# A change to a kernel

A Trainium2 kernel in raw Bass. Each change is traced through the code before it is run; then its result is given, and at the end why.

## The inputs

From the reference program:

~~~python
D_MODEL = 1024
BATCH = 1
SEQ = 256
DEPTH = 2
MEM_LEN = 256
HEAD_DIM = 64
ROPE_THETA = 10000.0
NORM_EPS = 1e-6
BLOCK = 128
SWA_HEADS = 8
SWA_KV_HEADS = 2
SWA_WINDOW = 128
MLA_HEADS = 8
MLA_Q_RANK = 384
MLA_KV_RANK = 256
MLA_NOPE_DIM = 64
MLA_ROPE_DIM = 32
MLA_V_DIM = 64
A_Q = SWA_HEADS * HEAD_DIM
A_KV = SWA_KV_HEADS * HEAD_DIM
EVEN_IN = A_Q + 2 * A_KV + MLA_Q_RANK + MLA_KV_RANK + MLA_ROPE_DIM
EVEN_SPLITS = [A_Q, A_Q + A_KV, A_Q + 2 * A_KV, A_Q + 2 * A_KV + MLA_Q_RANK,
               A_Q + 2 * A_KV + MLA_Q_RANK + MLA_KV_RANK]
EVEN_OUT = SWA_HEADS * HEAD_DIM + MLA_HEADS * MLA_V_DIM
DIL_HEADS = D_MODEL // HEAD_DIM
DIL_PATTERNS = ((128, 1), (512, 4), (2048, 16))
X_HEADS = 4
X_HEAD_DIM = 128
FFN_HIDDEN = -(-8 * D_MODEL // (3 * 256)) * 256
GRID_W = 64
CTX_LEN = 256
EPS = 1e-6
POOL_WINDOWS = (2, 4, 8, 16)
POOL_GROUPS = 4
POOL_GROUP_DIM = D_MODEL // 16
POOL_WIDTH = POOL_GROUPS * POOL_GROUP_DIM
SGU_CHUNK = 128
SGU_HEADS = 4
NA_KH = 8
def setup_inputs(seed=0):
    out = dict(first_inputs(seed))
    for name, value in second_inputs(seed + 1).items():
        if name != "x":
            out[name + "_2"] = value
    return out
def setup_inputs(seed=0):
    import zlib
    import numpy as np
    out = dict(_drawn_inputs(seed))
    spreads = {}
    factors = {'l0_mix_norm': 8.0,
     'l0_sinks': 7.463,
     'l0_q_norm': 8.0,
     'l0_kv_norm': 8.0,
     'l0_x_norm': 8.0,
     'l0_mem_norm': 8.0,
     'l0_ffn_norm': 6.231,
     'l1_mix_norm': 8.0,
     'l1_x_norm': 8.0,
     'l1_mem_norm': 8.0,
     'l1_ffn_norm': 6.571,
     'ctx_2': 21.48,
     'pool_scale_2': 2.708,
     'na_rpb_2': 7.528,
     'c_ctx_2': 8.0}
    for name, (base, spread) in spreads.items():
        noise = np.random.default_rng([zlib.crc32(name.encode()), seed]).standard_normal(out[name].shape)
        drawn = base * np.exp(spread * noise) if base else spread * noise
        out[name] = jnp.asarray(drawn.astype(out[name].dtype))
    for name, factor in factors.items():
        out[name] = (out[name] * factor).astype(out[name].dtype)
    return out
~~~

## The kernel

This version passes the check below. Parts that the changes do not touch are left out, as marked.

~~~python
from contextlib import ExitStack
import numpy as np
import concourse.bass as bass
from concourse import mybir
F32 = mybir.dt.float32
F32R = mybir.dt.float32r
I32 = mybir.dt.int32
ACT = mybir.ActivationFunctionType
ALU = mybir.AluOpType
AX = mybir.AxisListType
P = 128
D = 1024
KD = D // P
S = 256
NB = S // P
NEG = -1.0e30
# ... lines 17 to 20 left out
BANK = 512
SLOT = 2048
NRAW = 2
NSPLIT = 2
# ... lines 25 to 31 stand in the diff
VEC_A = [("l0_mix_norm", 8), ("l0_x_norm", 8), ("l0_mem_norm", 8), ("l0_ffn_norm", 8),
         ("l1_mix_norm", 8), ("l1_x_norm", 8), ("l1_mem_norm", 8), ("l1_ffn_norm", 8),
# ... lines 34 to 40 left out
        for name, rows in vecs:
# ... lines 42 to 45 left out
def constants():
    c = np.zeros((P, NCONST), np.float32)
    def put(name, a):
        lo, hi = CONST_COLS[name]
        c[:, lo:hi] = a
# ... lines 51 to 71 left out
    put("window", np.tile(np.where(inside, 0.0, NEG), (2, 4)))
# ... lines 73 to 79 left out
    put("sin_axial", np.sin(ang))
    inv32 = (np.float32(10000.0) ** (-np.arange(0, 64, 2, dtype=np.float32) / np.float32(64))).astype(np.float32)
    put("freq64", np.tile(inv32, 4)[:, None])
    inv16 = (np.float32(10000.0) ** (-np.arange(0, 32, 2, dtype=np.float32) / np.float32(32))).astype(np.float32)
# ... lines 84 to 89 stand in the diff
    d = q - np.arange(S)[None, :]
    causal = np.where(d >= 0, 0.0, NEG)
    swa = np.where((d >= 0) & (d <= 127), 0.0, NEG)
    n = np.zeros((S, S))
    for window, dil in ((128, 1), (512, 4), (2048, 16)):
# ... lines 95 to 107 left out
def build(nc, A, out):
    vcol = vec_columns()
    ctx = ExitStack()
    with ctx:
        def sb(name, shape, dt=F32):
            return ctx.enter_context(nc.sbuf_tensor(name, shape, dt))
        def sem(name):
            return ctx.enter_context(nc.semaphore(name))
# ... lines 116 to 118 left out
        RAW = sb("raw", [P, NRAW, SLOT])
        WH = sb("w_high", [P, NSPLIT, SLOT], F32R)
        WL = sb("w_low", [P, NSPLIT, SLOT], F32R)
        WK = sb("work", [P, 6400])
        BIAS = sb("bias", [P, NB, NA_H, S])
        MASK = sb("mask", [P, 3 * BANK])
        CST = sb("cst", [P, NCONST])
        ROPE = sb("rope", [P, 4, S])
        SM = sb("scores", [P, 3, BANK])
        PT = sb("probs_t", [P, 2, BANK])
        RSTD = sb("rstd", [P, 2 * S])
        TMP = sb("tmp", [P, 2, BANK])
        VEC = sb("vec", [P, 256])
        MODC = sb("mod", [P, 96, 2])
        MGAIN = sb("mgain", [P, 2, KD, 2])
        SILC = sb("silc", [P, KD, 32])
        SINK = sb("sink", [P, 2, SWA_H])
        STAT = sb("stat", [P, 3, 8])
        EPSC = sb("eps", [P, 1])
        SCRATCH = sb("scratch", [P, 16])
        BN = sb("bn", [P, 4, 10])
        PSACC = [ctx.enter_context(nc.psum_tensor(f"acc{i}", [P, BANK], F32)) for i in range(4)]
        PSS = [ctx.enter_context(nc.psum_tensor(f"pss{i}", [P, BANK], F32)) for i in range(2)]
        PST = ctx.enter_context(nc.psum_tensor("pst", [P, BANK], F32))
        PSO = ctx.enter_context(nc.psum_tensor("pso", [P, BANK], F32))
        SKEW = nc.dram_tensor("skew", [2, 120, 64, 127], F32, kind="Internal").ap()
        def const(name, rows=P):
            lo, hi = CONST_COLS[name]
            return CST[0:rows, lo:hi]
        ident, ones = const("ident"), const("ones")
# ... lines 149 to 161 left out
            def __init__(self, high, low):
                self.high, self.low = high, low
# ... lines 164 to 188 left out
        sq1 = wk(4352, KD, S)
        sq_x = view(BIAS, 0, (KD, S))
        sq2 = wk(0, KD, 2 * S)
# ... lines 192 to 203 left out
        ot = hr(0, 8, S)
# ... lines 205 to 209 left out
        order = []
        def kp(w):
            return w.rearrange("(k p) n -> p k n", p=P)
        def part(src, base, n, at=0):
# ... lines 214 to 216 left out
        def full(w, cols=256):
# ... lines 218 to 220 left out
        mod_units = [(l, c) for l in range(2) for c in range(0, 6 * D, 256)]
        mod_used, ahead = [], []
        def modulation(n):
            for l, c in mod_units[len(mod_used):len(mod_used) + n]:
                unit(part(kp(A["w_mod_2"][l])[:, :, c:c + 256], 0, 256), split=False)
                mod_used.append(1)
        SWA_LOTS, DIL_LOTS = 2, 1
        MODS = 8
        FFN_CHUNKS = [(0, 8), (8, 8), (16, 6)]
        ffn_turns = [("in", 0), ("in", 1), ("out", 0), ("in", 2), ("out", 1), ("out", 2)]
        def ffn2_turns(T):
            n = FFN2 // P * T // 2048
            turns = [("in", 0)]
            for c in range(n):
                turns += ([("in", c + 1)] if c + 1 < n else []) + [("out", c)]
            return turns
# ... lines 237 to 247 left out
        for l in range(2):
# ... lines 249 to 256 left out
            for kind, c in ffn_turns:
                first, tiles = FFN_CHUNKS[c]
# ... lines 259 to 266 left out
        for l in range(2):
# ... lines 268 to 279 left out
            for kind, c in ffn2_turns(T):
# ... lines 281 to 286 left out
                else:
                    cols = SLOT // tiles
                    for m in range(0, D, cols):
                        unit(part(kp(A["w_ff2_2"][l])[:, tiles * c:tiles * (c + 1), m:m + cols], 0, cols))
                        if l == 0 and m == 0:
# ... lines 292 to 298 stand in the diff
        for i, u in enumerate(order):
            if u[0]:
# ... lines 301 to 307 left out
        slot_of, landed, total = {}, {}, [0] * NRAW
# ... lines 309 to 319 left out
        swa_tasks = [two_blocks(halves(q_t(4, S), h, 0, S), swa_k[64 * (h % 2):64 * (h % 2) + 64, h // 4, :],
                                64 ** -0.5, swa, [va[:, b, 64 * (h // 4):64 * (h // 4) + 64] for b in range(NB)],
                                ot.tiles(h // 2, h // 2 + 1), 64, h, sink=h) for h in range(SWA_H)]
        mla_tasks = [two_blocks(mq[0:96, h, :], mk[0:96, h, :], 96 ** -0.5, causal,
                                [mv[:, b, 64 * h:64 * h + 64] for b in range(NB)],
                                ot.tiles(4 + h // 2, 5 + h // 2), 64, h) for h in range(MLA_H)]
        dil_tasks = [two_blocks(halves(q_t(8, S), h, 0, S), halves(k_t(8, S), h, 0, S), 64 ** -0.5, dil,
# ... lines 327 to 331 left out
        def na_tasks(l):
            T = 2 * S if l == 0 else S
            q, k = q_t(4, T), k_t(4, 2 * S)
            tasks = [dict(q=[halves(q, h, P * b, P * b + P)],
# ... lines 336 to 349 left out
        w_full = [sem(f"w_full{i}") for i in range(NRAW)]
        w_high = sem("w_high_done")
# ... lines 352 to 357 stand in the diff
        bias_done = sem("bias_done")
        phase = sem("phase")
# ... lines 360 to 367 left out
        s_free = sem("s_free")
# ... lines 369 to 376 left out
        o_free = sem("o_free")
# ... lines 378 to 385 left out
        out_sem = sem("out_sem")
        split_free = {}
# ... lines 388 to 393 stand in the diff
            return [list(range(i, min(i + per, m))) for i in range(0, m, per)]
# ... lines 395 to 409 left out
        sin_axial, cos_axial = table(const, "sin_axial"), table(const, "cos_axial")
# ... lines 411 to 419 left out
        FIRST = 4
# ... lines 421 to 427 stand in the diff
                fence(pe, st)
            def take(kt, n, base=0):
                s = st["split"]
                assert order[st["unit"]][0]
# ... lines 432 to 439 left out
            def bank():
                g = st["acc"]
                st["acc"] += 1
                if g >= 4:
                    pe.wait_ge(acc_free[g % 4], g // 4)
                return PSACC[g % 4]
# ... lines 446 to 456 left out
            def arriving(groups, ready):
                kt = len(groups[0][0][1])
                for k in range(kt):
                    need(ready(k))
                    for outs in groups:
# ... lines 462 to 466 left out
                        if k == kt - 1:
                            ins.then_inc(acc_full, 1)
            def groups_of(groups, ready):
                if ready is None:
                    for g in groups:
                        for dst, triples in g(bank()):
                            ins = product(dst, triples)
                        ins.then_inc(acc_full, 1)
# ... lines 475 to 494 left out
            def project(n, src, T=S, ready=None, m=2, kt=KD):
                for i in range(n):
                    turned(grid(take(kt, m * P), kt, m * P), [P * j for j in range(m)], src, kt, T,
                           ready=ready if i == 0 else None)
                    used()
            def values(n, src=None, blocks=(0, 1), ready=None):
                for i in range(n):
# ... lines 502 to 532 stand in the diff
                    st["sq"] += 1
                    pe.wait_ge(sq_done, st["sq"])
                    ins = mm(b[:, 0:T], ones, sq[:, k, 0:T], start=k == 0, stop=k == nt - 1)
                ins.then_inc(acc_full, 1)
            def copied(g):
                pe.wait_ge(acc_free[g % 4], g // 4 + 1)
            def rotate(raw, rot, name, g):
                copied(g)
                for r in raw:
                    rotated.setdefault(name, []).append(st["acc"])
                    st["rope"] += 1
                    b = bank()
                    p0, n = r.start_partition(), r.shape[0]
                    for j in range(r.shape[1]):
                        ins = mm(b[p0:p0 + n, S * j:S * j + S], rot[p0:p0 + n, p0:p0 + n], r[:, j, :],
# ... lines 548 to 555 stand in the diff
                def scores(i):
                    t = tasks[i - first]
                    if i >= 2:
                        pe.wait_ge(s_free, i - 1)
# ... lines 560 to 577 left out
                def output(i):
                    t = tasks[i - first]
                    pe.wait_ge(t_copied, i + 1)
                    if st["lot"] > 0 and (i == first or tasks[i - first - 1]["dst"] is not None):
                        pe.wait_ge(o_free, st["lot"])
# ... lines 583 to 588 left out
                    if t["dst"] is not None:
                        st["lot"] += 1
                        st["store"] += 1
                scores(first)
                scores(first + 1)
# ... lines 594 to 603 stand in the diff
                output(last - 1)
                st["task"] = last
            def by_tile(T):
                base, per = st["store"], BANK // T
                st["store"] += -(-KD // per)
                return lambda k: base + k // per + 1
            def turn_in(src):
                for j in range(4):
# ... lines 612 to 616 left out
                    ins.then_inc(acc_full, 1)
# ... lines 618 to 623 left out
            nc.tensor.transpose(b[:, 128:244], raw_vec[0:116, 1, :], ident[0:116, 0:116]).then_inc(acc_full, 1)
# ... lines 625 to 631 left out
            for l in range(2):
# ... lines 633 to 636 left out
                if l == 0:
# ... lines 638 to 646 left out
                    product(b[0:96, S:2 * S], [((wh[:, k, 64:160], wl[:, k, 64:160]),
                                                (AT[:, 0, k, 0:S], AT[:, 1, k, 0:S])) for k in range(KD)])\
                        .then_inc(acc_full, 1)
# ... lines 650 to 666 left out
                    for t in range(NB):
                        c = slice(P * t, P * t + P)
                        b = bank()
                        product(b[:].rearrange("p (h d) -> p h d", h=8),
                                [((ckvn.high[:, k, c], ckvn.low[:, k, c]), (heads(wh, k), heads(wl, k)))
                                 for k in range(2)]).then_inc(acc_full, 1)
                    used()
                    attention(swa_tasks + mla_tasks, SWA_LOTS)
                else:
                    for i in range(9):
# ... lines 677 to 680 left out
                        if i:
                            rotate(dil_raw[i - 1:i], const("rot64"), "dil", st["acc"] - 2 - (i > 1))
# ... lines 683 to 690 stand in the diff
                values(2, blocks=(2, 3))
                project(2, at_pair, ready=by_tile(S))
                attention(x_tasks)
                project(2, ot, m=4, kt=4, ready=by_head_tile(4))
# ... lines 695 to 710 left out
            for l in range(2):
# ... lines 712 to 721 left out
                ins.then_inc(acc_full, 1)
# ... lines 723 to 741 left out
                for s in range(T // S):
# ... lines 743 to 751 left out
                    ins.then_inc(acc_full, 1)
# ... lines 753 to 773 left out
                project(4, at_pair, T, ready=ready)
                mean_square(sq2 if T == 2 * S else sq1, KD, T)
# ... lines 776 to 787 stand in the diff
                            project(1, at_pair, T, ready=ready)
                            ready = None
                            step()
                        st["store"] += tiles * T // BANK
                        done[c] = st["store"]
                    else:
                        need(done[c])
                        cols = SLOT // tiles
                        for m in range(D // cols):
# ... lines 797 to 804 stand in the diff
                for j in range(2):
                    b = bank()
                    for k in range(4):
                        ins = nc.tensor.transpose(b[:, P * k:P * k + P], out_t[:, 4 * j + k, P * t:P * t + P], ident)
                    ins.then_inc(acc_full, 1)
            assert st["unit"] == len(order)
        @block.gpsimd
        def _(pool):
# ... lines 813 to 815 left out
            nc.gpsimd.memset(SILC[:], 0.0).then_inc(pad_zero, 1)
            def skew():
                pool.wait_ge(o_full, st["task"])
# ... lines 819 to 824 left out
                for i in range(16):
                    pool.wait_ge(w_low, ffn_split[0] + 2 * i)
                    l, j = i // 8, i % 8
                    src = bass.AP(tensor=WK[:].tensor, offset=127 * l, ap=[[6400, 120], [0, 8], [1, 127]])
                    pool.dma_start(SKEW[l][:, 8 * j:8 * j + 8, :], src).then_inc(skew_w, 16)
            def rope(raw, cosv, name):
                for g, r in zip(rotated[name], raw):
                    pool.wait_ge(acc_full, g + 1)
# ... lines 833 to 835 left out
            def attention(tasks):
                for t in tasks:
                    i = st["task"]
                    pool.wait_ge(inv_done, i + 1)
                    p = SM[:, i % 3, 0:S]
                    nc.gpsimd.tensor_scalar(p, p, STAT[:, i % 3, 6:7], None, ALU.mult).then_inc(p_done, 1)
                    st["task"] += 1
            def bias(l):
                if l == 0:
                    pool.wait_ge(skew_w, 16 * 18)
                for r in range(4):
                    for i in range(4):
                        src = bass.AP(tensor=SKEW.tensor, offset=(l * 120 + i + 7 - r) * 64 * 127 + 63,
                                      ap=[[126, 64], [15 * 64 * 127, NA_H], [1, 64]])
                        dst = BIAS[64 * (r % 2):64 * (r % 2) + 64, r // 2, :, 64 * i:64 * i + 64]
                        pool.dma_start(dst, src).then_inc(bias_in, 16)
# ... lines 852 to 855 left out
                nc.gpsimd.tensor_tensor(flat, flat, every, ALU.add).then_inc(bias_done, 1)
# ... lines 857 to 865 left out
            for l in range(2):
                if l:
                    pool.wait_ge(s_free, st["task"])
                nc.gpsimd.memset(wpool, 0.0).then_inc(pad_zero, 1)
                bias(l)
                rope(na_raw(2 * S if l == 0 else S), cos_axial, f"na{l}")
                attention(na_tasks(l))
            go()
# ... lines 874 to 880 stand in the diff
                     TMP[:, 0, 0:S].bitcast(I32)),
# ... lines 882 to 888 left out
                act.dma_start(dst, src).then_inc(done, 16)
            def bank():
                g = st["acc"]
                st["acc"] += 1
                act.wait_ge(acc_full, g + 1)
                return PSACC[g % 4], acc_free[g % 4]
            def split(n=1):
                for _ in range(n):
                    s = st["split"]
                    if s >= len(split_ids):
                        return
                    st["split"] += 1
                    u = split_ids[s]
                    act.wait_ge(w_full[slot_of[u]], landed[u])
                    if s >= NSPLIT:
                        act.wait_ge(*split_free[s - NSPLIT])
                    nw = order[u][1]
                    nc.scalar.activation(WH[:, s % NSPLIT, 0:nw], RAW[:, slot_of[u], 0:nw], ACT.Copy)\
                        .then_inc(w_high, 1)
            def copy_out(dst, src=lambda b: b[:, 0:BANK]):
                b, free = bank()
                nc.scalar.activation(dst, src(b), ACT.Copy).then_inc(free, 1)
# ... lines 911 to 913 left out
            def squares(src, sq, nt, T, res=False):
                nc.scalar.activation(SCRATCH[:, st["roots"]:st["roots"] + 1], EPSC[:], ACT.Sqrt)
                st["roots"] += 1
                for k in range(nt):
                    if res:
# ... lines 919 to 933 stand in the diff
                        for k in range(KD * i // n, KD * (i + 1) // n):
                            nc.scalar.activation(sq[:, k, 0:T], XC[:, k, 0:T], ACT.Square).then_inc(sq_done, 1)
                st["acc"] += n
            def root(nt, T, at=0):
                b, free = bank()
                nc.scalar.activation(RSTD[:, at:at + T], b[:, 0:T], ACT.Sqrt, scale=1.0 / (nt * P),
                                     bias=EPSC[:]).then_inc(free, 1)
            def tmp_like(i, d):
                return view(TMP, BANK * (i % 2), tuple(d.shape[1:]))
            def highs(dsts, ready=None):
                for d in dsts:
# ... lines 945 to 951 left out
                    nc.scalar.activation(d.high, tmp_like(i, d.high), ACT.Copy).then_inc(high_done, 1)
            def shifted_highs(l, which, T):
                k = 0
                for d in chunks(at_pair.tokens(0, T), KD, T):
# ... lines 956 to 960 left out
                    for j in range(d.high.shape[1]):
                        for s in range(T // S):
                            c, m = slice(S * s, S * s + S), 48 * l + 24 * which + k
                            ins = nc.scalar.activation(d.high[:, j, c], t[:, j, c], ACT.Identity,
                                                       bias=MODC[:, m, s:s + 1])
                        k += 1
                    ins.then_inc(high_done, 1)
# ... lines 968 to 975 stand in the diff
                        act.wait_ge(o_full, j - 1)
                    nc.scalar.activation(PT[:, j % 2, :], PST[:], ACT.Copy).then_inc(t_copied, 1)
                def output(j):
                    d = tasks[j - first]["dst"]
                    if d is not None:
                        st["lot"] += 1
                        highs([d], ready=(o_free, st["lot"]))
                for t in tasks:
                    i = st["task"]
                    act.wait_ge(max_done, i + 1)
                    n = BANK // t["nq"]
                    for j in range(t["nq"]):
                        s = SM[:, i % 3, n * j:n * j + n]
                        ins = nc.scalar.activation(s, s, ACT.Exp, bias=STAT[:, i % 3, j:j + 1],
                                                   accum_out=STAT[:, i % 3, 4 + j:5 + j])
                    if t["sink"] is not None:
                        ins = nc.scalar.activation(STAT[:, i % 3, 2:4], STAT[:, i % 3, 0:2], ACT.Exp,
                                                   bias=SINK[:, 0, t["sink"]:t["sink"] + 1])
# ... lines 994 to 1010 stand in the diff
                    copy_out(dst[:, 2 * j:2 * j + 2, :], shape2)
            act.wait_ge(pad_zero, 2)
            b, free = bank()
            nc.scalar.activation(VEC[:, 0:117], b[:, 0:117], ACT.Copy)
            nc.scalar.activation(VEC[:, 128:244], b[:, 128:244], ACT.Copy).then_inc(free, 1)
# ... lines 1016 to 1025 left out
            for l in range(2):
# ... lines 1027 to 1031 left out
                if l == 0:
# ... lines 1033 to 1039 left out
                    b, free = bank()
                    nc.scalar.activation(va, b[:, 0:S].rearrange("p (a n) -> p a n", a=2), ACT.Copy)
                    nc.scalar.activation(kr[:, 0, :], b[64:96, S:2 * S], ACT.Copy).then_inc(free, 1)
# ... lines 1043 to 1068 left out
                        copy_out(mk[0:64, 2 * i:2 * i + 2, :], lambda b: shape2(b)[0:64])
                    st["acc"] += 5
# ... lines 1071 to 1077 stand in the diff
                        copy_out(dst, shape2)
                        split()
                        st["acc"] += i > 0
                    for i in range(4):
# ... lines 1082 to 1093 stand in the diff
                st["res"] = first + st["res"]
                squares(XC, sq1, KD, S, res=True)
# ... lines 1096 to 1114 left out
                for kind, c in ffn_turns:
                    tiles = FFN_CHUNKS[c][1]
                    if kind == "in":
                        for m in range(0, tiles, 2):
                            b, free = bank()
# ... lines 1120 to 1122 left out
                            nc.scalar.activation(SM[:, i % 2, :], b[:], ACT.Silu).then_inc(free, 1)
# ... lines 1124 to 1136 left out
            for l in range(2):
# ... lines 1138 to 1190 left out
                for b3 in range(3):
                    for m in range(KD):
                        b, free = bank()
# ... lines 1194 to 1197 left out
                        nc.scalar.activation(SM[:, i % 2, 0:T], b[:, 0:T], ACT.Sigmoid).then_inc(free, 1)
# ... lines 1199 to 1202 left out
                residual_squares(4, sq2 if T == 2 * S else sq1, T)
                root(KD, T)
# ... lines 1205 to 1213 stand in the diff
                                if m or c or n[0]:
                                    act.wait_ge(stored, st["store"])
                                nc.scalar.activation(SM[:, i % 2, :], b[:], ACT.Relu).then_inc(relu_done, 1)
                                st["sig"] += 1
# ... lines 1218 to 1232 stand in the diff
                for j in range(2):
                    copy_out(out_nat[:, b, BANK * j:BANK * j + BANK])
# ... lines 1235 to 1240 left out
        def _(dve):
# ... lines 1242 to 1250 left out
            def bank():
                g = st["acc"]
                st["acc"] += 1
                dve.wait_ge(acc_full, g + 1)
                return PSACC[g % 4], acc_free[g % 4]
            def own(free):
                dve.wait_ge(free, (st["acc"] - 1) // 4 + 1)
            def split(n=1):
                for _ in range(n):
                    s = st["split"]
                    if s >= len(split_ids):
                        return
                    st["split"] += 1
                    u = split_ids[s]
                    dve.wait_ge(w_high, s + 1)
                    nw = order[u][1]
                    V.tensor_tensor(WL[:, s % NSPLIT, 0:nw], RAW[:, slot_of[u], 0:nw],
                                    WH[:, s % NSPLIT, 0:nw].bitcast(F32), ALU.subtract).then_inc(w_low, 1)
                    raw_free[u] = (w_low, s + 1)
# ... lines 1270 to 1339 left out
            def memory(l, lo=0, hi=4):
                gain = vcol[f"l{l}_mem_norm"]
                for n, d in list(enumerate(mem_chunks()))[lo:hi]:
                    i = room()
                    t = tmp_like(i, d.high)
                    for j in range(2):
                        k = 2 * n + j
                        ins = V.tensor_scalar(t[:, j, :], memn[:, k, :], VEC[:, gain + k:gain + k + 1], None, ALU.mult)
# ... lines 1348 to 1364 stand in the diff
                    ins.then_inc(rope_done, 1)
                    dve.wait_ge(rope_done, st["turned"])
                dve.wait_ge(stored, st["store"])
                for i, r in enumerate(raw):
                    b, free = bank()
# ... lines 1370 to 1373 left out
                    V.tensor_tensor(tmp, rot, sinv(r), ALU.mult).then_inc(free, 1)
# ... lines 1375 to 1383 left out
            def residual_bank(m, gate, T):
                b, free = bank()
                if gate is None:
                    dst = XC[:, m[0]:m[-1] + 1, 0:S]
                    V.tensor_tensor(dst, dst, b[:, 0:BANK].rearrange("p (a n) -> p a n", a=2), ALU.add)\
                        .then_inc(free, 1)
                else:
                    for j, k in enumerate(m):
                        for s in range(T // S):
                            c = slice(S * s, S * s + S)
                            ins = V.scalar_tensor_tensor(XC[:, k, c], b[:, T * j + S * s:T * j + S * s + S],
# ... lines 1395 to 1402 stand in the diff
                    sm = STAT[:, i % 3, 4:4 + t["nq"]]
                    if t["sink"] is not None:
                        link(V.tensor_tensor(sm, sm, STAT[:, i % 3, 2:4], ALU.add))
# ... lines 1406 to 1409 left out
                def output(i):
                    t = tasks[i - first]
                    if t["dst"] is not None:
                        dve.wait_ge(o_full, i + 1)
                        n = room()
                        V.tensor_copy(tmp_like(n, t["dst"].high), PSO[:, 0:S].rearrange("p (a n) -> p a n", a=1))\
                            .then_inc(o_free, 1)
                        pending.append((n, t["dst"], None))
                for t in tasks:
# ... lines 1419 to 1430 left out
                    ins.then_inc(s_free, 1)
                    dve.wait_ge(s_free, i + 1)
# ... lines 1433 to 1437 left out
                        ins = V.tensor_scalar(nmax, nmax, SINK[:, 1, h:h + 1], None, ALU.min)
# ... lines 1439 to 1449 stand in the diff
            dve.wait_ge(first_in, 16 * FIRST)
            posf, turns = SM[:, 1, 0:S], SM[:, 1, S:2 * S]
# ... lines 1452 to 1471 left out
            for l in range(2):
# ... lines 1473 to 1476 left out
                if l == 0:
# ... lines 1478 to 1489 left out
                    rope(swa_raw, sin64)
                    st["acc"] += 8
                    split(2)
# ... lines 1493 to 1499 stand in the diff
                        split()
                        if i:
# ... lines 1502 to 1513 stand in the diff
                split(4)
                st["acc"] += 3 + 2
                attention(x_tasks)
# ... lines 1517 to 1523 left out
                for kind, c in ffn_turns:
                    tiles = FFN_CHUNKS[c][1]
                    if kind == "in":
                        for m in range(0, tiles, 2):
# ... lines 1528 to 1531 left out
                            b, free = bank()
                            i = room()
                            d = hidden(c, S).tiles(m, m + 2)
                            V.tensor_tensor(TMP[:, i % 2, :], SM[:, st["sig"] % 2, :], b[:], ALU.mult).then_inc(free, 1)
# ... lines 1536 to 1547 left out
            for l in range(2):
# ... lines 1549 to 1580 left out
                for s in range(T // S):
                    b, free = bank()
# ... lines 1583 to 1598 left out
                for b3 in range(3):
                    for m in range(KD):
# ... lines 1601 to 1603 left out
                        b, free = bank()
# ... lines 1605 to 1608 left out
                        V.tensor_tensor(tmp if b3 else y, SM[:, i % 2, 0:T], b[:, 0:T], ALU.mult).then_inc(free, 1)
# ... lines 1610 to 1625 left out
                        split()
# ... lines 1627 to 1635 stand in the diff
                                dve.wait_ge(relu_done, st["relu"])
                                i = room()
                                V.tensor_tensor(TMP[:, i % 2, :], SM[:, st["sig"] % 2, :], b[:], ALU.mult)\
                                    .then_inc(free, 1)
# ... lines 1640 to 1643 left out
                    else:
                        nu = D * tiles // SLOT
                        nbk = 8 * T // BANK
                        for i in range(nu):
                            for m in banks(8, T)[i * nbk // nu:(i + 1) * nbk // nu]:
# ... lines 1649 to 1656 stand in the diff
        @block.sync
        def _(sp):
            for at, i in enumerate(landing):
                if at >= NRAW:
                    sp.wait_ge(*raw_free[landing[at - NRAW]])
                for base, n, col, src in order[i][2]:
                    kt = src.shape[1]
                    slot = RAW[:, at % NRAW, base:base + kt * n].rearrange("p (k n) -> p k n", k=kt)
                    sp.dma_start(slot[:, :, col:col + src.shape[2]], src).then_inc(w_full[at % NRAW], 16)
# ... lines 1666 to 1685 left out
~~~

## The check

Each version is built for the chip and then run in the instruction-level simulator with its race detector on. The run must end, and the outputs must be finite and agree with the reference within bounds. A version can fail by a data race, a semaphore race, a deadlock, NaN or inf, wrong values, a read of memory that it has not written, or a refusal by the build. The simulator fills memory that was never written with NaN and refuses most reads of bytes that still belong to an earlier tile.

## Change 1, to the kernel above

~~~diff
--- before.py
+++ after.py
@@ -25,7 +25,8 @@
 CONST_COLS = {}
 _at = 0
 for _name, _width in (("ident", 128), ("ones", 128), ("rot64", 128), ("rot_mla", 128), ("rot_axial", 128),
-                      ("window", 256), ("cos_axial", 256), ("sin_axial", 256), ("freq64", 1), ("freq_mla", 1)):
+                      ("window", 256), ("cos_axial", 256), ("sin_axial", 256), ("freq64", 1), ("freq_mla", 1),
+                      ("sel", 2)):
     CONST_COLS[_name] = (_at, _at + _width)
     _at += _width
 NCONST = _at
@@ -84,6 +85,10 @@
     f = np.zeros((P, 1))
     f[64:96, 0] = np.tile(inv16, 2)
     put("freq_mla", f)
+    sel = np.zeros((P, 2))
+    for g in range(4):
+        sel[32 * g, 0] = sel[32 * g + 1, 1] = 1.0
+    put("sel", sel)
     return c
 def masks():
     q = np.arange(S)[:, None]
@@ -292,7 +297,6 @@
                             modulation(1)
                             ahead.append(len(order) - 1)
         assert len(mod_used) == len(mod_units)
-        FFN2_LOTS = (1, 4, 7)
         split_ids = [i for i, u in enumerate(order) if u[0]]
         landing = split_ids[0:NSPLIT]
         nth = 0
@@ -352,6 +356,8 @@
         w_low = sem("w_low_done")
         w_free = sem("w_free")
         rows_copied = sem("rows_copied")
+        cols_full = sem("cols_full")
+        cols_free = sem("cols_free")
         acc_full = sem("acc_full")
         acc_free = [sem(f"acc_free{i}") for i in range(4)]
         rope_done = sem("rope_done")
@@ -388,6 +394,7 @@
         rotated = {}
         ffn_split = []
         raw_free = {}
+        pair_bank, cols_bank = {}, {}
         block = ctx.enter_context(nc.Block())
         def banks(m, T):
             per = BANK // T
@@ -421,7 +428,7 @@
         @block.tensor
         def _(pe):
             st = {"phase": 0, "acc": 0, "unit": 0, "split": 0, "task": 0, "sq": 0, "lot": 0, "freed": 0, "store": 0,
-                  "lots": 0, "rope": 0}
+                  "pair": 0, "rope": 0}
             mm = nc.tensor.matmul
             waited = [0]
             def go():
@@ -502,31 +509,37 @@
                     straight(grid(take(KD, 256), KD, 256), 256, src or at_pair, KD, list(blocks),
                              ready if i == 0 else None)
                     used()
-            class Modulation:
-                def __init__(self, b):
-                    self.i, self.b = 0, b
-                def step(self):
-                    u = st["unit"]
-                    assert not order[u][0] and self.i < MODS
-                    st["unit"] += 1
-                    pe.wait_ge(w_full[slot_of[u]], landed[u])
-                    w = RAW[:, slot_of[u], :].rearrange("p (k n) -> p k n", k=KD)
-                    r, c = 32 * (self.i // 2), 256 * (self.i % 2)
-                    for k in range(KD):
-                        ins = mm(self.b[r:r + 32, c:c + 256], SILC[:, k, :], w[:, k, :],
-                                 start=k == 0, stop=k == KD - 1)
-                    self.i += 1
-                    ins.then_inc(w_free, 1)
-                    st["freed"] += 1
-                    raw_free[u] = (w_free, st["freed"])
-            def modulation_columns(lots=1):
-                st["lots"] += lots
-                pe.wait_ge(rows_copied, st["lots"])
-                for rows in (RSTD[:], SM[:, 2, :])[0:lots]:
-                    b = bank()
-                    for c in range(4):
-                        ins = nc.tensor.transpose(b[:, P * c:P * c + P], rows[:, P * c:P * c + P], ident)
-                    ins.then_inc(acc_full, 1)
+            def modulate(accs, cols):
+                u, q = st["unit"], st["freed"]
+                assert not order[u][0]
+                st["unit"] += 1
+                if q % 2 and q > 2:
+                    columns()
+                if q % 2 == 0:
+                    pair_bank[q // 2], cols_bank[q // 2] = accs[q // 2 % 2], cols
+                pe.wait_ge(w_full[slot_of[u]], landed[u])
+                w = RAW[:, slot_of[u], :].rearrange("p (k n) -> p k n", k=KD)
+                c = 256 * (q % 2)
+                for k in range(KD):
+                    r = 32 * (k % 4)
+                    ins = mm(pair_bank[q // 2][r:r + 32, c:c + 256], SILC[:, k, :], w[:, k, :],
+                             start=k < 4, stop=k >= 4)
+                ins.then_inc(w_free, 1)
+                st["freed"] += 1
+                raw_free[u] = (w_free, st["freed"])
+            def columns():
+                p = st["pair"]
+                st["pair"] += 1
+                pe.wait_ge(rows_copied, p + 1)
+                if p:
+                    pe.wait_ge(cols_free, p)
+                for c in range(4):
+                    ins = mm(cols_bank[p][:, 2 * c:2 * c + 2], RSTD[:, P * c:P * c + P], const("sel"),
+                             start=True, stop=True)
+                ins.then_inc(cols_full, 1)
+            def all_columns():
+                while st["pair"] < st["freed"] // 2:
+                    columns()
             def mean_square(sq, nt, T):
                 b = bank()
                 for k in range(nt):
@@ -548,8 +561,10 @@
                                  start=True, stop=True)
                     ins.then_inc(acc_full, 1)
             def attention(tasks, lots=0):
-                mods = [Modulation(PSACC[(st["acc"] + 2 + i) % 4]) for i in range(lots)]
-                copied(st["acc"] - 1)
+                accs = [PSACC[(st["acc"] + 1 + i) % 4] for i in range(2)]
+                cols = PSACC[(st["acc"] + 3) % 4]
+                for g in range(st["acc"] - 4 if lots else st["acc"] - 1, st["acc"]):
+                    copied(g)
                 pe.wait_ge(rope_done, st["rope"])
                 first = st["task"]
                 last = first + len(tasks)
@@ -594,10 +609,8 @@
                 for i in range(first, last):
                     if i + 2 < last:
                         scores(i + 2)
-                    if mods and (i - first) % (len(tasks) // (lots * MODS)) == 0:
-                        if mods[0].i == MODS:
-                            mods.pop(0)
-                        mods[0].step()
+                    if lots and (i - first) % (len(tasks) // (lots * MODS)) == 0:
+                        modulate(accs, cols)
                     turn(i)
                     if i > first:
                         output(i - 1)
@@ -683,8 +696,10 @@
                     values(3)
                     attention(dil_tasks, DIL_LOTS)
                 project(1, ot, ready=by_head_tile(8))
-                modulation_columns(DIL_LOTS if l else SWA_LOTS)
-                project(3, ot)
+                all_columns()
+                project(2, ot)
+                pe.wait_ge(cols_free, st["pair"])
+                project(1, ot)
                 project(1, at_pair.tokens(S, 2 * S))
                 mean_square(sq1, KD, S)
                 project(1, at_pair.tokens(S, 2 * S))
@@ -776,12 +791,11 @@
                 ready = by_tile(T)
                 tiles = 2048 // T
                 done = {}
-                mods = [Modulation(b) for b in (PSO, PSS[0], PSS[1])]
+                pe.wait_ge(s_free, st["task"])
+                pe.wait_ge(o_free, st["lot"])
                 def step():
                     if l == 0:
-                        if mods[0].i == MODS:
-                            mods.pop(0)
-                        mods[0].step()
+                        modulate((PSO, PSS[0]), PSS[1])
                 for kind, c in ffn2_turns(T):
                     if kind == "in":
                         for m in range(tiles // 2):
@@ -797,8 +811,9 @@
                             project(1, hidden(c, T), T, m=cols // P, kt=tiles)
                             if m == 0:
                                 step()
-                        if l == 0 and c in FFN2_LOTS:
-                            modulation_columns()
+                if l == 0:
+                    all_columns()
+                    pe.wait_ge(cols_free, st["pair"])
             mean_square(sq1, KD, S)
             go()
             for t in range(NB):
@@ -874,7 +889,7 @@
         @block.scalar
         def _(act):
             st = {"phase": 0, "chain": 0, "acc": 0, "task": 0, "sig": 0, "split": 0, "store": 0, "res": [], "lot": 0,
-                  "mods": 0, "roots": 0}
+                  "pair": 0, "roots": 0}
             go = lambda: fence(act, st)
             for done, src, dst in (
                     (first_in, bass.AP(tensor=A["positions"].tensor, offset=0, ap=[[0, P], [1, S]]),
@@ -919,15 +934,13 @@
                         g = st["res"][k * len(st["res"]) // nt]
                         act.wait_ge(acc_free[g % 4], g // 4 + 1)
                     nc.scalar.activation(sq[:, k, 0:T], src[:, k, 0:T], ACT.Square).then_inc(sq_done, 1)
-            def residual_squares(units, sq, T, rows=None):
+            def residual_squares(units, sq, T):
                 nc.scalar.activation(SCRATCH[:, st["roots"]:st["roots"] + 1], EPSC[:], ACT.Sqrt)
                 st["roots"] += 1
                 n = KD * T // BANK
                 for u in range(units):
                     if u < units - 1:
                         split()
-                    elif rows is not None:
-                        modulation_rows(rows)
                     for i in range(n * u // units, n * (u + 1) // units):
                         g = st["acc"] + i
                         act.wait_ge(acc_free[g % 4], g // 4 + 1)
@@ -968,8 +981,9 @@
             def shape(n):
                 return lambda b: b[:, 0:BANK].rearrange("p (a n) -> p a n", a=n)
             shape2 = shape(2)
-            def attention(tasks):
+            def attention(tasks, lots=0):
                 first = st["task"]
+                pairs = st["pair"]
                 def probs(j):
                     act.wait_ge(t_full, j + 1)
                     if j >= 2:
@@ -994,17 +1008,20 @@
                     ins.then_inc(exp_done, 1)
                     if i > first:
                         probs(i - 1)
+                    if lots:
+                        modulation_rows(pairs + (i - first) * lots * MODS // len(tasks) // 2)
                     if i > first + 2:
                         output(i - 3)
                     st["task"] += 1
                 probs(st["task"] - 1)
                 for j in range(max(first, st["task"] - 3), st["task"]):
                     output(j)
-            def modulation_rows(*src):
-                for b, rows in zip(src, (RSTD[:], SM[:, 2, :])):
-                    st["mods"] += MODS
-                    act.wait_ge(w_free, st["mods"])
-                    nc.scalar.activation(rows, b[:], ACT.Copy).then_inc(rows_copied, 1)
+            def modulation_rows(upto):
+                while st["pair"] < upto:
+                    p = st["pair"]
+                    st["pair"] += 1
+                    act.wait_ge(w_free, 2 * p + 2)
+                    nc.scalar.activation(RSTD[:], pair_bank[p][:], ACT.Copy).then_inc(rows_copied, 1)
             def turned_in(dst):
                 st["res"] = list(range(st["acc"], st["acc"] + 4))
                 for j in range(4):
@@ -1071,7 +1088,7 @@
                     for i in range(NB):
                         copy_out(mv[:, i, :])
                     split()
-                    attention(swa_tasks + mla_tasks)
+                    attention(swa_tasks + mla_tasks, SWA_LOTS)
                 else:
                     act.wait_ge(skew_w, 16 * 18)
                     for i, dst in enumerate(dil_raw):
@@ -1082,12 +1099,10 @@
                         copy_out(v_dil[:, :, S * i:S * i + S], shape2)
                         split()
                         st["acc"] += i == 0
-                    attention(dil_tasks)
-                lots = DIL_LOTS if l else SWA_LOTS
-                modulation_rows(*[PSACC[(st["acc"] + 2 + i) % 4] for i in range(lots)])
+                    attention(dil_tasks, DIL_LOTS)
+                modulation_rows(l * SWA_LOTS * MODS // 2 + (DIL_LOTS if l else SWA_LOTS) * MODS // 2)
                 residual(1)
                 split()
-                st["acc"] += lots
                 first = st["res"]
                 residual(3)
                 split(3)
@@ -1205,9 +1220,13 @@
                 split()
                 shifted_highs(l, 1, T)
                 tiles = 2048 // T
+                steps = 2 * st["pair"]
                 for kind, c in ffn2_turns(T):
                     if kind == "in":
                         for m in range(0, tiles, 2):
+                            if l == 0:
+                                modulation_rows((steps - 1) // 2)
+                                steps += 1
                             for n in banks(2, T):
                                 b, free = bank()
                                 g, i = st["acc"] - 1, st["sig"]
@@ -1218,15 +1237,17 @@
                                 highs([hidden(c, T).tiles(m + n[0], m + n[-1] + 1)],
                                       ready=(acc_free[g % 4], g // 4 + 1))
                             split()
-                    elif (kind, c) == ffn2_turns(T)[-1]:
-                        residual_squares(D * tiles // SLOT, sq2 if l == 0 else sq1, T, rows=PSS[1] if l == 0 else None)
-                        st["acc"] += l == 0
                     else:
-                        st["acc"] += 8 * T // BANK
-                        split(D * tiles // SLOT)
-                        if l == 0 and c in FFN2_LOTS:
-                            modulation_rows((PSO, PSS[0])[FFN2_LOTS.index(c)])
-                            st["acc"] += 1
+                        if l == 0:
+                            modulation_rows((steps - 1) // 2)
+                            steps += 1
+                        if (kind, c) == ffn2_turns(T)[-1]:
+                            residual_squares(D * tiles // SLOT, sq2 if l == 0 else sq1, T)
+                        else:
+                            st["acc"] += 8 * T // BANK
+                            split(D * tiles // SLOT)
+                if l == 0:
+                    modulation_rows(len(mod_units) // 2)
             root(KD, S)
             go()
             for b in range(NB):
@@ -1348,17 +1369,18 @@
                     ins.then_inc(val_done, 1)
                     pending.append((i, d, None))
                 flush()
-            def modulation():
-                n = MODS
-                b, free = bank()
-                m = 2 * st["mod"]
-                bm = vcol["b_mod_2"] + m
-                four = lambda a: a.rearrange("p (j c) -> p j c", c=4)
-                for s in range(2):
-                    cols = b[:].rearrange("p (c j r) -> p j c r", c=4, r=32)[:, 0:n // 2, :, s]
-                    ins = V.tensor_tensor(four(MODC[:, m:m + 2 * n, s]), cols, four(VEC[:, bm:bm + 2 * n]), ALU.add)
-                ins.then_inc(free, 1)
-                st["mod"] += n
+            def modulation(upto):
+                while st["mod"] < upto:
+                    p = st["mod"]
+                    st["mod"] += 1
+                    dve.wait_ge(cols_full, p + 1)
+                    bm = vcol["b_mod_2"] + 4 * p
+                    bias = VEC[:, bm:bm + 4]
+                    V.tensor_tensor(MODC[:, 4 * p:4 * p + 4, :],
+                                    cols_bank[p][:, 0:8].rearrange("p (c s) -> p c s", s=2),
+                                    bass.AP(tensor=bias.tensor, offset=bias.offset,
+                                            ap=[list(bias.ap[0]), list(bias.ap[1]), [0, 2]]), ALU.add)\
+                        .then_inc(cols_free, 1)
             def rope(raw, sinv, wide=None):
                 def turned(ins):
                     st["turned"] += 1
@@ -1395,8 +1417,9 @@
                                                          MODC[:, gate + k, s:s + 1], XC[:, k, c], ALU.mult, ALU.add)
                     ins.then_inc(free, 1)
                 own(free)
-            def attention(tasks):
+            def attention(tasks, lots=0):
                 first = st["task"]
+                pairs = st["mod"]
                 def inverse(i):
                     t = tasks[i - first]
                     dve.wait_ge(exp_done, i + 1)
@@ -1439,11 +1462,15 @@
                     ins.then_inc(max_done, 1)
                     if i > first:
                         inverse(i - 1)
+                    if lots:
+                        modulation(pairs + ((i - first - 1) * lots * MODS // len(tasks) - 1) // 2)
                     if i > first + 2:
                         output(i - 3)
                     st["task"] += 1
                 n = st["task"]
                 inverse(n - 1)
+                if lots:
+                    modulation(pairs + (lots * MODS - 2) // 2)
                 for i in range(n - 3, n):
                     output(i)
                 flush()
@@ -1493,7 +1520,7 @@
                     rope(mla_raw, sin_mla, wide=mk[64:96, :, :])
                     st["acc"] += 2
                     split()
-                    attention(swa_tasks + mla_tasks)
+                    attention(swa_tasks + mla_tasks, SWA_LOTS)
                 else:
                     for i in range(9):
                         st["acc"] += 1
@@ -1502,12 +1529,12 @@
                             rope(dil_raw[i - 1:i], sin64)
                     split(3)
                     st["acc"] += 3
-                    attention(dil_tasks)
+                    attention(dil_tasks, DIL_LOTS)
                 for m in banks(8, S):
                     residual_bank(m, None, S)
                     split()
-                    for _ in range((DIL_LOTS if l else SWA_LOTS) if m[0] == 0 else 0):
-                        modulation()
+                    if m[0] == 0:
+                        modulation(l * SWA_LOTS * MODS // 2 + (DIL_LOTS if l else SWA_LOTS) * MODS // 2)
                 st["acc"] += 1
                 split()
                 norm(XC, chunks(at_pair.tokens(0, S), KD, S), S, vcol[f"l{l}_x_norm"], halfway=split)
@@ -1627,9 +1654,16 @@
                 mod_norm(l, 1, T)
                 split()
                 tiles = 2048 // T
+                steps = 2 * st["mod"]
                 for kind, c in ffn2_turns(T):
+                    if l == 0 and kind == "out":
+                        modulation((steps - 2) // 2)
+                        steps += 1
                     if kind == "in":
                         for m in range(0, tiles, 2):
+                            if l == 0:
+                                modulation((steps - 2) // 2)
+                                steps += 1
                             for n in banks(2, T):
                                 b, free = bank()
                                 st["relu"] += 1
@@ -1649,8 +1683,8 @@
                                 residual_bank(m, 48 * l + 40, T)
                             if i < nu - 1 or (kind, c) != ffn2_turns(T)[-1]:
                                 split()
-                        if l == 0 and c in FFN2_LOTS:
-                            modulation()
+                if l == 0:
+                    modulation(len(mod_units) // 2)
             plain_norm(XC, out_t, vcol["final_g_2"])
             go()
             assert st["split"] == len(split_ids)
~~~

### Trace

1. Hunks in order.
   - `CONST_COLS` gains `("sel", 2)`, and `constants()` sets rows 32g to column 0 and rows 32g+1 to column 1.
   - `FFN2_LOTS` goes. Semaphores `cols_full`, `cols_free` and dicts `pair_bank`, `cols_bank` arrive. PE state `lots` becomes `pair`.
   - `Modulation` and `modulation_columns` become `modulate`, `columns`, `all_columns`, using PSUM banks `accs` and `cols`, the row buffer `RSTD`, and semaphores `w_free`, `rows_copied`, `cols_full`, `cols_free`.
   - PE `attention` picks three PSACC banks and waits on four old banks. The projections after it are reordered around `all_columns()`.
   - PE FFN2: `modulate((PSO, PSS[0]), PSS[1])`, with a drain at the end.
   - ACT: `modulation_rows(upto)` copies pair by pair into `RSTD` inside attention and FFN2. The `st["acc"] += lots` lines go.
   - DVE: `modulation(upto)` writes `MODC` four columns at a time. Calls are spread through attention and FFN2.

2. Arithmetic of `modulate`. `r = 32 * (k % 4)`: k=0..3 start in quadrants 0..3, and k=4..7 accumulate in the same quadrants. For odd q, `c = 256`, and the start clears has-written bits over the whole bank in that quadrant. Does it destroy the c=0 half? The Trainium skill (PSUM) states that `first_mm` clears bits, not data, and the c=0 sums are finished by then. Closed. All 128 rows and 512 columns get written by a pair, so `RSTD[:]` copied from the bank holds no unwritten PSUM.

3. `columns`: output `[128, 2]` is `RSTD[:, 128c:128c+128].T @ sel`, so column s sums rows 32g+s over g. These are the four partial sums for SILC column s. The old reader used `r=32` with index s, hence rows 32j+s, so the meaning of SILC columns 0 and 1 matches. `const("sel")` is 128 x 2 fp32 and RSTD is fp32. The four starts write disjoint column pairs, and clearing bits leaves earlier data. Values agree.

4. DVE `modulation`: output `MODC[:, 4p:4p+4, :]` is [P,4,2]. Inputs are `cols_bank[p][:, 0:8]` as [P,4,2] and a bias AP with last step 0 and count 2. There is one PSUM input, an fp32 write to SBUF, and no second PSUM tensor. A pair spans 512 columns, which is 4 groups of 128, so `4 * p` is the same place as the old `2 * mod` in units of 256. Legal.

5. Layer 0 attention on the PE: 16 tasks, lots 2, MODS 8, so `len(tasks) // (lots * MODS)` is 1 and one unit goes per task, q = 0..15.
   - q=0 sets `pair_bank[0]`; q=1 is odd but not above 2; `w_free` reaches 2.
   - q=3 calls `columns()` with p=0, waiting `rows_copied >= 1`. ACT at its task 2 has `modulation_rows(2 * 16 // 16 // 2)` = upto 1, and waits `w_free >= 2`, already met by q=1.
   - Could ACT task 2 be stuck behind the PE? It needs `max_done` 3, and `probs(1)` needs turn 1, issued before q=3. Not stuck.
   - q=5 does columns(1), and so on to q=15 doing columns(6).
   At loop end `st["pair"]` is 7 and `freed` is 16.

6. Buffer reuse in that span. RSTD for pair p+1 is written after `w_free >= 2p+4`, that is after q=2p+3, whose matmuls follow columns(p) in the PE queue. The Trainium skill says matmuls start and complete in program order, so the read of RSTD is done. Bank of pair p is rewritten at q=2p+4, after columns(p) waited `rows_copied >= p+1`. `cols` is rewritten only after `cols_free >= p`. All ordered.

7. DVE in that span: at task i upto is `(i - 2) // 2`; i=4 gives 1, waiting `cols_full >= 1`, posted at PE q=3. The PE reaches it after `scores(5)`, needing `s_free` 4, already given by tasks 0..3. No cycle. The last call has upto 7, posted at q=15.

8. After attention: `project(1, ot)` uses bank acc, which is neither an `accs` bank nor `cols`. `all_columns()` runs `while st["pair"] < st["freed"] // 2`: 7 < 8, so columns(7) runs, with `rows_copied` 8 from ACT's post-attention `modulation_rows(8)`, `w_free` 16 met. Now `pair` = 8 and `freed` = 16. `project(2)` takes acc+1 and acc+2, already copied; acc+3 is taken after `cols_free >= 8`. DVE's `modulation(8)` follows its first residual bank, whose product precedes columns(7) on the PE. Sound.

9. Layer 1 attention: `dil_tasks`, lots 1, 16 tasks (D/64 heads), so one unit every 2 tasks, starting with q = 16 and `pair` = 8. Does the lag between `columns` and the units still hold after the drain?
   - Task 0, q=16: even, so `pair_bank[8]` and `cols_bank[8]` are set; `w_free` goes to 17.
   - Task 2, q=17: `if q % 2 and q > 2: columns()` is true. `p = st["pair"]` = 8, so it executes `pe.wait_ge(rows_copied, 9)` before the matmuls of q=17.
   - ACT posts the ninth `rows_copied` only for p=8, after `act.wait_ge(w_free, 2 * p + 2)`, i.e. 18.
   - `w_free` gets its 18th increment from `ins.then_inc(w_free, 1)` at the end of q=17, behind that very wait.

10. Could another increment free it? In the printed code `w_free` is incremented only in `modulate`, and the old ACT waits at multiples of MODS counted the same units; `rows_copied` comes only from `modulation_rows`, in order of pair. Does `freed` really stand at 16? It is raised once per unit, 16 in layer 0, and the assertion-checked units are all consumed through `modulate`. The omitted feed-forward lines run between the layers; ACT's own formula `l * SWA_LOTS * MODS // 2` gives 8 pairs before layer 1, in agreement. The guard `q > 2` covers only the very first pair, whereas the drain empties the lag at each phase end. PE waits on ACT, ACT waits on PE: a cycle.

11. The remaining place repeats it: FFN2 would begin at q=24 with `pair` = 12, and q=25 would call columns(12), waiting `rows_copied` 13, while ACT wants `w_free` 26. ACT's `(steps - 1) // 2` reaches 13 only at steps 27, which assumes columns(12) comes later than q=25. It is never reached.

12. Weighing: layer 0 is ordered and numerically right on the printed lines. At the second modulation unit of layer 1 attention the PE stops on `rows_copied >= 9`, ACT on `w_free >= 18`. This depends on no timing, so every schedule meets it. The forecast is a hang in layer 1 attention.

Verdict before the run: it deadlocks (chance of passing: 3 in 100).

### Result

The version deadlocked.

~~~text
DeadlockException: Deadlock detected!
simulate(): machine quiescent with 17 timeline(s) still parked — deadlock:
  core 0 I-14707: parked on SemWait { wait: SyncWait { sync_type: semaphore, id: 135, ant_name: Some("inv_done"), wait_mode: sem_ge_imm, wait_value: Some(25), wait_reg: None }, receive_overhead_ns: 35 }
  core 0 I-15601: parked on SemWait { wait: SyncWait { sync_type: semaphore, id: 138, ant_name: Some("t_full"), wait_mode: sem_ge_imm, wait_value: Some(23), wait_reg: None }, receive_overhead_ns: 4 }
  core 0 I-18289: parked on SemWait { wait: SyncWait { sync_type: semaphore, id: 140, ant_name: Some("o_full"), wait_mode: sem_ge_imm, wait_value: Some(22), wait_reg: None }, receive_overhead_ns: 11 }
[cut]
~~~

## Trying a fix

Step 9 found it. The message, cut before `rows_copied`, fits: with four `x_tasks` (likely), layer 1's third task is 22, whose `turn` would post ACT's `t_full` 23 and precede DVE's `o_full` 22; Pool's `inv_done` 25 follows. `columns()` must run only for a finished pair.

~~~diff
--- before.py
+++ after.py
@@ -514,5 +514,5 @@
                 assert not order[u][0]
                 st["unit"] += 1
-                if q % 2 and q > 2:
+                if q % 2 and st["pair"] < q // 2:
                     columns()
                 if q % 2 == 0:
~~~

At q=17 and q=25 the guard reads 8 < 8 and 12 < 12, so no wait precedes the pair's own matmuls; q=19 and q=27 resume with `columns()` 8 and 12. The lag then matches ACT's and DVE's counts, and `RSTD` keeps its order through `w_free`. Layer 0 is unchanged. The feed-forward phase has not run yet: its left-out unit landing order or the banks `PSO` and `PSS` could hide a second fault. Chance of passing: 80 in 100.

The patched version passed the check.

The run confirms that the guard closes the deadlock in the simulator; the patched version was not run on a chip. It cures the fault and gives up no part of the change: the same guard mends q = 25. "No wait precedes the pair's own matmuls" is false: `pe.wait_ge(w_full[slot_of[u]], landed[u])` still does; only the waits inside `columns()`, on `rows_copied` and `cols_free`, are gone from there. The four `x_tasks` were a guess at left-out lines, marked likely.

## Why change 1 failed

The rule comes from the code: a row copy is triggered by its pair's second unit, so the wait for that copy has to stand behind that unit in PE's queue. Before the change, `modulation_columns` ran only after a whole lot's units had been issued, so its wait could not hold back their matmuls. A chip would hang too: the unmet wait follows from the code's order and semaphores, though not run there.

The trace in hindsight. The forecast was right by the right cause; steps 9 and 10 decided it.

Step 12 is false in "ACT on `w_free >= 18`". ACT's upto becomes 9 only at the fifth dilated task (4 * 8 // 16 // 2 = 1), and it likely parks one task earlier, in `probs` of the third. The cycle still closes through PE.

Step 9's sixteen dilated tasks and step 10's count of 16 freed units lean on partly unprinted lines; the parked values agree with them. Step 11's second place was not reached in the failing run; the patched version makes no `columns()` call there. The passing run also supports the layer 0 reasoning of steps 5 to 8 in the simulator.

To carry over. When a software pipeline is drained between phases, check the lag condition at the first steps of every later phase, not only at the start: a guard on the global count, like `q > 2`, does not re-establish the lag.
